# A change to a kernel

A Trainium2 kernel in Tile. Each change is traced through the code before it is run; then its result is given, and at the end why.

## The inputs

From the reference program:

~~~python
D_MODEL = 1024
BATCH = 1
SEQ = 512
DEPTH = 2
HEAD_DIM = 64
D_MIX = D_MODEL
N_HEADS_A = 4
N_HEADS_B = 4
N_HEADS_C = D_MIX // HEAD_DIM - N_HEADS_A - N_HEADS_B
ROPE_DIM = HEAD_DIM // 4
ROPE_THETA = 500000.0
MOBA_BLOCK = 256
MOBA_TOPK = 3
DSA_TOPK = 256
IDX_HEADS = 8
IDX_DIM = 64
Q_BLOCK = 128
D_FF = 2816
N_MOD = 9
RMS_EPS = 1e-6
NEG = -1e30
kernel_name = "hymba_style_moba_dsa_stickbreaking_macaron"
SPLIT_SIZES = (N_HEADS_A * HEAD_DIM, N_HEADS_A * HEAD_DIM, N_HEADS_A * HEAD_DIM,
               N_HEADS_B * HEAD_DIM, N_HEADS_B * HEAD_DIM, N_HEADS_B * HEAD_DIM,
               IDX_HEADS * IDX_DIM, IDX_DIM, IDX_HEADS,
               N_HEADS_C * HEAD_DIM, N_HEADS_C * HEAD_DIM, N_HEADS_C * HEAD_DIM)
D_IN = sum(SPLIT_SIZES)
_drawn_inputs = setup_inputs
def setup_inputs(seed: int = 0) -> dict:
    key = jax.random.key(seed)
    ks = jax.random.split(key, 12)
    f32 = jnp.float32
    x = jax.random.normal(ks[0], (BATCH, SEQ, D_MODEL), f32)
    c = jax.random.normal(ks[1], (BATCH, D_MODEL), f32)
    w_ada = jax.random.normal(ks[2], (DEPTH, D_MODEL, N_MOD * D_MODEL), f32) * D_MODEL ** -0.5
    b_ada = 0.01 * jax.random.normal(ks[3], (DEPTH, N_MOD * D_MODEL), f32)
    norm_g = 1.0 + 0.02 * jax.random.normal(ks[4], (DEPTH, 3, D_MODEL), f32)
    w_in = jax.random.normal(ks[5], (DEPTH, D_MODEL, D_IN), f32) * D_MODEL ** -0.5
    qk_g = 1.0 + 0.02 * jax.random.normal(ks[6], (DEPTH, 4, HEAD_DIM), f32)
    out_g = 1.0 + 0.02 * jax.random.normal(ks[7], (DEPTH, D_MIX), f32)
    w_out = jax.random.normal(ks[8], (DEPTH, D_MIX, D_MODEL), f32) * D_MIX ** -0.5
    ffn_w1 = jax.random.normal(ks[9], (DEPTH, 2, D_MODEL, D_FF), f32) * D_MODEL ** -0.5
    ffn_w3 = jax.random.normal(ks[10], (DEPTH, 2, D_MODEL, D_FF), f32) * D_MODEL ** -0.5
    ffn_w2 = jax.random.normal(ks[11], (DEPTH, 2, D_FF, D_MODEL), f32) * D_FF ** -0.5
    return {"x": x, "c": c, "w_ada": w_ada, "b_ada": b_ada, "norm_g": norm_g, "w_in": w_in,
            "qk_g": qk_g, "out_g": out_g, "w_out": w_out, "ffn_w1": ffn_w1,
            "ffn_w3": ffn_w3, "ffn_w2": ffn_w2}
def setup_inputs(seed=0):
    import zlib
    import numpy as np
    out = dict(_drawn_inputs(seed))
    spreads = {}
    factors = {'b_ada': 2.696, 'norm_g': 2.812, 'qk_g': 8.0, 'out_g': 3.873}
    for name, (base, spread) in spreads.items():
        noise = np.random.default_rng([zlib.crc32(name.encode()), seed]).standard_normal(out[name].shape)
        drawn = base * np.exp(spread * noise) if base else spread * noise
        out[name] = __import__('jax').numpy.asarray(drawn.astype(out[name].dtype))
    for name, factor in factors.items():
        out[name] = (out[name] * factor).astype(out[name].dtype)
    return out
~~~

## The kernel

This version passes the check below. Lines that stand in the diff are not repeated here, as marked.

~~~python
from contextlib import ExitStack
import numpy as np
import concourse.bass as bass
import concourse.tile as tile
from concourse import mybir
F32 = mybir.dt.float32
F32R = mybir.dt.float32r
I32 = mybir.dt.int32
AF = mybir.ActivationFunctionType
# ... lines 10 to 16 stand in the diff
D = 1024
KC = D // P
FF = 2816
NF = FF // P
HALF = NF // 2
DEPTH = 2
NMOD = 9
HD = 64
RD = 16
EPS = 1e-6
NEG = -1e30
TAKEN = -3e38
TOPK = 128
# ... lines 30 to 39 stand in the diff
        for fc in range(hf * HALF, (hf + 1) * HALF):
            for w in ("ffn_w1", "ffn_w3"):
                yield [(w, (l, f), k, ((fc * P, (fc + 1) * P),)) for k in range(KC)]
        flat = [("ffn_w2", (l, f), k, ((m * P, (m + 1) * P),))
                for m in range(KC) for k in range(hf * HALF, (hf + 1) * HALF)]
        for i in range(0, len(flat), 8):
            yield flat[i:i + 8]
def cols_blocks(l, ranges):
    n = sum(b - a for a, b in ranges)
    per = 1024 // n
    for k in range(0, KC, per):
        yield [("w_in", (l,), kk, ranges) for kk in range(k, min(k + per, KC))]
MIX_GROUPS = {
    "qi0": ((QI, QI + 256),),
    "qi1": ((QI + 256, QI + 512),),
    "kiv": ((KI, KI + 72), (VC, VC + 256)),
    "vc": ((VC + 256, VC + 512),),
    "va": ((VA, VA + 256),),
    "vb": ((VB, VB + 256),),
}
for _j in range(2):
    MIX_GROUPS["qka%d" % _j] = ((QA + _j * P, QA + (_j + 1) * P), (KA + _j * P, KA + (_j + 1) * P))
    MIX_GROUPS["qkb%d" % _j] = ((QB + _j * P, QB + (_j + 1) * P), (KB + _j * P, KB + (_j + 1) * P))
for _j in range(4):
    MIX_GROUPS["qc%d" % _j] = ((QC + _j * P, QC + (_j + 1) * P),)
    MIX_GROUPS["kc%d" % _j] = ((KCC + _j * P, KCC + (_j + 1) * P),)
MIX_ORDER = ["kiv", "qi0", "qi1", "qc0", "kc0", "qc1", "kc1", "qc2", "kc2", "vc", "qc3", "kc3",
             "qka0", "va", "qka1", "qkb0", "vb", "qkb1"]
# ... lines 68 to 74 stand in the diff
    for l in range(DEPTH):
        out += list(ffn_blocks(l, 0))
        out += list(mix_blocks(l))
        out += list(ffn_blocks(l, 1))
    return out
PIECES = weight_pieces()
class Net:
    def __init__(self, tc, ctx, io):
        self.tc, self.nc, self.ctx, self.io = tc, tc.nc, ctx, io
        self.n = 0
        self.cp = ctx.enter_context(tc.tile_pool(name="consts", bufs=1))
# ... lines 86 to 92 stand in the diff
    def name(self, s):
        self.n += 1
        return "%s_%d" % (s, self.n)
    def t(self, pool, tag, shape, dt=F32, bufs=1):
        return pool.tile(shape, dt, tag=tag, name=self.name(tag), bufs=bufs)
    def setup(self):
# ... lines 99 to 106 stand in the diff
        self.qkg = ld("qkg", [P, DEPTH, 4, HD], io["qk_g"])
        self.rope = ld("rope", [P, 2, NT, RD], io["rope"])
# ... lines 109 to 121 stand in the diff
        self.piece += 1
        blocks = PIECES[self.piece]
        n = sum(sum(b - a for a, b in blk[3]) for blk in blocks)
        raw = self.t(self.wp, "raw", [P, 1024], bufs=3)
        nc.sync.dma_start(raw[:, :n], self.io["w"][self.piece, :, :n])
        hi = self.t(self.wp, "whi", [P, 1024], F32R, bufs=4)
        lo = self.t(self.wp, "wlo", [P, 1024], F32R, bufs=4)
        nc.scalar.copy(hi[:, :n], raw[:, :n])
        nc.vector.tensor_sub(lo[:, :n], raw[:, :n], hi.bitcast(F32)[:, :n])
        c = 0
        for blk in blocks:
            w = sum(b - a for a, b in blk[3])
            self.queue.append((blk, hi[:, c:c + w], lo[:, c:c + w]))
            c += w
    def weight(self, *key):
        if not self.queue:
            self.load_piece()
        blk, hi, lo = self.queue.pop(0)
        assert blk == key, (blk, key)
        return hi, lo
    def mm3(self, out, l, r, start, stop, **kw):
        mm = self.nc.tensor.matmul
        mm(out, l[0], r[0], start=start, stop=False, **kw)
        mm(out, l[0], r[1], start=False, stop=False, **kw)
        mm(out, l[1], r[0], start=False, stop=stop, **kw)
    def rsqrt(self, ss, shape, inv):
        nc = self.nc
        mk = lambda tag: self.t(self.sp, "%s%d" % (tag, int(np.prod(shape[1:]))), shape, bufs=2)
        v, y, u = mk("rv"), mk("ry"), mk("ru")
        nc.vector.tensor_scalar(v, ss, inv, EPS, op0=ALU.mult, op1=ALU.add)
        nc.vector.tensor_scalar(y.bitcast(I32), v.bitcast(I32), -0.5, float(0x5F3759DF),
                                op0=ALU.mult, op1=ALU.add)
        for _ in range(3):
            nc.vector.tensor_mul(u, y, y)
            nc.vector.scalar_tensor_tensor(u, u, -0.5, v, op0=ALU.mult, op1=ALU.mult)
            nc.vector.scalar_tensor_tensor(y, u, 1.5, y, op0=ALU.add, op1=ALU.mult)
        return y
    def ada(self, l, v):
        nc, fp = self.nc, self.fp
        acc = self.t(fp, "adacc", [P, D], bufs=1)
        for k in range(KC):
            if k == KC // 2:
                yield
            w = self.t(fp, "adaw", [P, D], bufs=3)
            nc.sync.dma_start(w, self.io["w_ada"][l, k * P:(k + 1) * P, v * D:(v + 1) * D])
            s = self.silc[:, k:k + 1]
            if k == 0:
                nc.vector.tensor_scalar(acc, w, s, None, op0=ALU.mult)
            else:
                nc.vector.scalar_tensor_tensor(acc, w, s, acc, op0=ALU.mult, op1=ALU.add)
        m = self.cp.tile([P, KC], F32, name="mod_%d_%d" % (l, v))
        for b in range(2):
            ps = self.t(self.ps, "b", [P, 4, P], bufs=8)
            for i in range(4):
                j = 4 * b + i
                nc.tensor.transpose(ps[:, i, :], acc[:, j * P:(j + 1) * P], self.ident)
            nc.vector.tensor_reduce(m[:, 4 * b:4 * b + 4], ps, axis=AX.X, op=ALU.add)
        nc.vector.tensor_add(m, m, self.bada[:, l, v, :])
        kind = v % 3
        if kind == 1:
            nc.vector.scalar_tensor_tensor(m, m, 1.0, self.normg[:, l * 3 + v // 3, :],
                                           op0=ALU.add, op1=ALU.mult)
        elif v in (2, 8):
            nc.vector.tensor_scalar(m, m, 0.5, None, op0=ALU.mult)
        self.mod[l, v] = m
        yield
    def ada_all(self, items):
        for l, v in items:
            yield from self.ada(l, v)
    def norm_begin(self):
        self.nacc = self.t(self.fp, "nacc", [P, S], bufs=1)
    def norm_add(self, m):
        nc = self.nc
        if m == 0:
            nc.scalar.activation(self.nacc, self.x[m], AF.Square)
        else:
            sq = self.t(self.fp, "nsq", [P, S], bufs=2)
            nc.scalar.activation(sq, self.x[m], AF.Square)
            nc.vector.tensor_add(self.nacc, self.nacc, sq)
    def norm_end(self, l, i):
        nc = self.nc
        ss = self.t(self.ps, "b", [P, NT, 2], bufs=8)
        for t in range(NT):
            nc.tensor.matmul(ss[:, t, :], self.nacc[:, t * P:(t + 1) * P], self.ones2,
                             start=True, stop=True)
# ... lines 207 to 214 stand in the diff
            tt = self.t(self.fp, "nt", [P, S], bufs=2)
            nc.vector.scalar_tensor_tensor(tt, self.x[k], a[:, k:k + 1], bc,
                                           op0=ALU.mult, op1=ALU.mult)
            hi = self.t(self.hp, "hh", [P, S], F32R, bufs=8)
            lo = self.t(self.hp, "hl", [P, S], F32R, bufs=8)
            nc.scalar.activation(hi, tt, AF.Identity, bias=b[:, k:k + 1])
            nc.vector.scalar_tensor_tensor(lo, tt, b[:, k:k + 1], hi.bitcast(F32),
                                           op0=ALU.add, op1=ALU.subtract)
            self.h.append((hi, lo))
    def ffn(self, l, f, filler):
        nc = self.nc
        for hf in range(2):
            g = []
            for fc in range(hf * HALF, (hf + 1) * HALF):
                pp = []
                for w in ("ffn_w1", "ffn_w3"):
                    ps = self.t(self.ps, "b", [P, S], bufs=8)
                    for k in range(KC):
                        wt = self.weight(w, (l, f), k, ((fc * P, (fc + 1) * P),))
                        self.mm3(ps, wt, self.h[k], k == 0, k == KC - 1)
                    pp.append(ps)
                sl = self.t(self.fp, "sil", [P, S], bufs=2)
                nc.scalar.activation(sl, pp[0], AF.Silu)
                gf = self.t(self.fp, "gf", [P, S], bufs=2)
                nc.vector.tensor_mul(gf, sl, pp[1])
                hi = self.t(self.fp, "gh", [P, S], F32R, bufs=HALF + 3)
                lo = self.t(self.fp, "gl", [P, S], F32R, bufs=HALF + 3)
                nc.scalar.copy(hi, gf)
                nc.vector.tensor_sub(lo, gf, hi.bitcast(F32))
                g.append((hi, lo))
                next(filler, None)
            gate = self.mod[l, 2 if f == 0 else 8]
            if hf == 1:
                self.norm_begin()
            for m in range(KC):
                ps = self.t(self.ps, "b", [P, S], bufs=8)
                for j in range(HALF):
                    wt = self.weight("ffn_w2", (l, f), hf * HALF + j, ((m * P, (m + 1) * P),))
                    self.mm3(ps, wt, g[j], j == 0, j == HALF - 1)
                nc.vector.scalar_tensor_tensor(self.x[m], ps, gate[:, m:m + 1], self.x[m],
                                               op0=ALU.mult, op1=ALU.add)
                if hf == 1:
                    yield m
    def open_ffn(self, es):
# ... lines 259 to 266 stand in the diff
        ws = [self.weight("w_in", (l,), k, rng) for k in range(KC)]
        for t in tiles:
            ps = self.t(self.pb, "b", [P, S], bufs=2)
            tok = slice(t * P, (t + 1) * P)
            for k in range(KC):
                hk = (self.h[k][0][:, tok], self.h[k][1][:, tok])
                self.mm3(ps[:, :n], hk, ws[k], k == 0, k == KC - 1)
            evac(t, ps)
    def proj_feat(self, l, grp):
        rng = MIX_GROUPS[grp]
        ps = self.t(self.pb, "b", [P, S], bufs=2)
# ... lines 278 to 290 stand in the diff
        n = len(tiles)
        ts = slice(tiles[0], tiles[-1] + 1)
        half = RD // 2
        bc = lambda i, s: self.rope[:, i, ts, None, s].to_broadcast([P, n, heads, s.stop - s.start])
        a = self.t(self.mp, "rl", [P, n, heads, RD], bufs=2)
        b = self.t(self.mp, "rl", [P, n, heads, RD], bufs=2)
        nc.vector.tensor_mul(a, x[:, :, :, 0:RD], bc(0, slice(0, RD)))
        nc.vector.tensor_mul(b[:, :, :, 0:half], x[:, :, :, half:RD], bc(1, slice(0, half)))
        nc.vector.tensor_mul(b[:, :, :, half:RD], x[:, :, :, 0:half], bc(1, slice(half, RD)))
        nc.vector.tensor_add(x[:, :, :, 0:RD], a, b)
    def to_feat(self, src, tiles):
        ps = self.t(self.pb, "b", [P, S], bufs=2)
        for t in tiles:
            self.nc.tensor.transpose(ps[:, t * P:(t + 1) * P], src(t), self.ident)
        lo = tiles[0] * P
        nc = self.nc
        hi_t = self.t(self.mp, "qk", [P, S], F32R, bufs=10)
        lo_t = self.t(self.mp, "qk", [P, S], F32R, bufs=10)
        nc.scalar.copy(hi_t[:, lo:], ps[:, lo:])
# ... lines 310 to 420 stand in the diff
            nc.scalar.copy(ki[:, t, 0, :], ps[:, 0:HD])
            nc.scalar.copy(self.wi[:, t, :], ps[:, HD:HD + NIH])
            for i, j in enumerate((4, 5)):
                c = HD + NIH + i * P
                self.put_v(self.v[j], t, ps[:, c:c + P])
        self.proj_tok(l, "kiv", range(NT), evac)
        self.do_rope(ki[:, :, 0:1, :], 1, list(range(NT)))
        nc.vector.tensor_copy(ki[:, :, 1, :], ki[:, :, 0, :])
        yield
        yield self.to_feat(lambda t: ki[:, t, :, :].rearrange("p a b -> p (a b)"), range(NT))
    def index_q(self, l, g):
        nc = self.nc
        tiles = range(1, NT)
        raw = self.t(self.mp, "tok", [P, NT, 256], bufs=2)
        self.proj_tok(l, "qi%d" % g, tiles, lambda t, ps: nc.scalar.copy(raw[:, t, :], ps[:, :256]))
# ... lines 436 to 461 stand in the diff
        for _ in range(TOPK // 8):
            m8 = self.t(self.sp, "m8", [P, 8], bufs=2)
            nc.vector.max(m8, sc)
            nc.vector.match_replace(sc, m8, sc, TAKEN)
        nc.vector.tensor_scalar(sc, sc, TAKEN / 2, NEG, op0=ALU.is_gt, op1=ALU.mult)
    def gains(self, l, gi):
        nc = self.nc
        g = self.t(self.mp, "gq", [P, 2, 2, HD], bufs=1)
        src = lambda i: self.qkg[:, l, gi + i, None, :].to_broadcast([P, 2, HD])
        nc.gpsimd.tensor_scalar(g[:, 0], src(0), HD ** -0.5, None, op0=ALU.mult)
        nc.gpsimd.tensor_copy(g[:, 1], src(1))
        return g.rearrange("p a h d -> p (a h) d")
    def qk_ab(self, l, grp, gains):
        nc, mp = self.nc, self.mp
        raw = self.t(mp, "tok", [P, NT, 256], bufs=2)
        ss = self.t(mp, "qss", [P, NT, 4], bufs=2)
        def evac(t, ps):
            nc.scalar.copy(raw[:, t, :], ps[:, :256])
            sq = self.t(mp, "rl", [P, 256], bufs=2)
            nc.scalar.activation(sq, ps[:, :256], AF.Square)
            nc.vector.tensor_reduce(ss[:, t, :], sq.rearrange("p (h d) -> p h d", d=HD),
                                    axis=AX.X, op=ALU.add)
        self.proj_tok(l, grp, range(NT), evac)
        y = self.rsqrt(ss, [P, NT, 4], 1.0 / HD)
        for t in range(NT):
            r3 = raw[:, t, :].rearrange("p (h d) -> p h d", d=HD)
            nc.vector.tensor_mul(r3, r3, y[:, t, :, None].to_broadcast([P, 4, HD]))
            nc.vector.tensor_mul(r3, r3, gains)
        self.do_rope(raw.rearrange("p t (h d) -> p t h d", d=HD), 4, list(range(NT)))
        yield
        yield [self.to_feat(lambda t: raw[:, t, j * P:(j + 1) * P], range(NT)) for j in range(2)]
    def qk_c(self, l, j):
        nc = self.nc
        ps = self.proj_feat(l, "qc%d" % j)
        q = [self.t(self.mp, "qk", [P, S], F32R, bufs=10) for _ in range(2)]
        nc.scalar.activation(q[0], ps, AF.Copy, scale=HD ** -0.5)
        nc.vector.scalar_tensor_tensor(q[1], ps, HD ** -0.5, q[0].bitcast(F32),
                                       op0=ALU.mult, op1=ALU.subtract)
        return q, self.split(self.proj_feat(l, "kc%d" % j), "qk", S, 10)
    def v_pairs(self, l, grp, chunks):
        vs = {j: self.new_v() for j in chunks}
        self.proj_tok(l, grp, range(NT), lambda t, ps: [
            self.put_v(vs[j], t, ps[:, i * P:(i + 1) * P]) for i, j in enumerate(chunks)])
        self.v.update(vs)
    def mix(self, l):
        nc, tc = self.nc, self.tc
        self.o, self.score = {}, {}
        causal = lambda t: self.causal[:, S - P * (t + 1):]
        sparse = lambda t: causal(t) if t == 0 else self.score[t]
        with ExitStack() as es:
            self.mp = es.enter_context(tc.tile_pool(name=self.name("mp"), bufs=1))
            self.p3 = es.enter_context(tc.tile_pool(name=self.name("p3"), bufs=1, space=PSUM))
# ... lines 514 to 519 stand in the diff
            g0 = self.index_q(l, 0)
            next(g0)
            kf = next(gk)
            g1 = self.index_q(l, 1)
            next(g1)
# ... lines 525 to 603 stand in the diff
            self.norm_add(m)
        for _ in self.ada_all([(0, 0), (0, 1)]):
            pass
        self.norm_end(0, 0)
        for l in range(DEPTH):
            fill = self.ada_all([(0, v) for v in range(2, NMOD)] if l == 0 else [(1, 8)])
# ... lines 610 to 625 stand in the diff
            fill = self.ada_all([] if last else [(1, v) for v in range(NMOD - 1)])
            for m in self.ffn(l, 1, fill):
                if last:
                    nc.scalar.dma_start(io["out"][:, m, :], self.x[m])
                else:
                    self.norm_add(m)
            if not last:
                self.norm_end(l + 1, 0)
        es.close()
        assert self.piece == len(PIECES) - 1 and not self.queue
def constants():
    pos = np.arange(S, dtype=np.float32)
    inv = (np.float32(500000.0) ** (-np.arange(0, RD, 2, dtype=np.float32) / np.float32(RD))).astype(np.float32)
    ang = pos[:, None] * inv[None, :]
    cos, sin = np.cos(ang).astype(np.float32), np.sin(ang).astype(np.float32)
    rope = np.stack([np.concatenate([cos, cos], 1), np.concatenate([-sin, sin], 1)])
    rope = np.ascontiguousarray(rope.reshape(2, NT, P, RD).transpose(2, 0, 1, 3))
    m = np.zeros((P, 6, P), np.float32)
    i = np.arange(P)
    m[:, 0] = np.eye(P)
    m[:, 1] = np.where(i[:, None] >= i[None, :], -1.0, 0.0)
    m[:, 2] = -1.0
    m[:, 3] = np.where(i[:, None] >= i[None, :], NEG, 0.0)
    m[:, 4] = np.where(i[None, :] > i[:, None], NEG, 0.0)
    m[:, 5, 0:2] = 1.0
    m[:64, 5, 2] = 1.0
    m[64:, 5, 3] = 1.0
    return {"rope": rope, "cmat": m}
def lay_out(x, c, w_ada, b_ada, norm_g, w_in, qk_g, out_g, w_out, ffn_w1, ffn_w3, ffn_w2):
    src = {"w_in": w_in, "w_out": w_out, "ffn_w1": ffn_w1, "ffn_w3": ffn_w3, "ffn_w2": ffn_w2}
    w = np.zeros((len(PIECES), P, 1024), np.float32)
    for i, blocks in enumerate(PIECES):
        o = 0
        for name, idx, k, ranges in blocks:
            a = src[name][idx]
            for c0, c1 in ranges:
                w[i, :, o:o + c1 - c0] = a[k * P:(k + 1) * P, c0:c1]
                o += c1 - c0
    feat = lambda a: np.ascontiguousarray(
        np.moveaxis(a.reshape(*a.shape[:-1], -1, P), -1, 0))
    return {
        "x": np.ascontiguousarray(x[0].T.reshape(KC, P, S).transpose(1, 0, 2)),
        "c": np.ascontiguousarray(c[0].reshape(KC, P).T),
        "w_ada": w_ada,
        "b_ada": feat(b_ada).reshape(P, DEPTH, NMOD, KC),
        "norm_g": feat(norm_g).reshape(P, DEPTH * 3, KC),
        "out_g": feat(out_g),
        "qk_g": np.ascontiguousarray(np.broadcast_to(qk_g[None], (P,) + qk_g.shape)),
        "w": w,
        **constants(),
    }
def build(nc, arrays):
    io = {n: nc.dram_tensor("in_%s_dram" % n, a.shape, F32, kind="ExternalInput").ap()
          for n, a in arrays.items()}
    io["out"] = nc.dram_tensor("out_0_dram", (P, KC, S), F32, kind="ExternalOutput").ap()
    with tile.TileContext(nc) as tc, ExitStack() as ctx:
        Net(tc, ctx, io).run()
def kernel(**inputs):
    import concourse.bacc as bacc
    from concourse.bass_utils import run_bass_kernel_spmd
    arrays = lay_out(**{n: np.asarray(a) for n, a in inputs.items()})
    nc = bacc.Bacc("TRN2", target_bir_lowering=False, num_devices=1)
    build(nc, arrays)
    r = run_bass_kernel_spmd(nc, [{"in_%s_dram" % n: np.ascontiguousarray(a) for n, a in arrays.items()}],
                             core_ids=[0])
    o = r.results[0]["out_0_dram"]
    return np.ascontiguousarray(o.transpose(1, 0, 2).reshape(D, S).T)[None]
~~~

## The check

Each version is built for the chip and then run in the instruction-level simulator with its race detector on. The run must end, and the outputs must be finite and agree with the reference within bounds. A version can fail by a data race, a semaphore race, a deadlock, NaN or inf, wrong values, a read of memory that it has not written, or a refusal by the build. The simulator fills memory that was never written with NaN and refuses most reads of bytes that still belong to an earlier tile. Tile gives a tile its slot at its first write; tiles of one tag take their slots in the order in which the code first writes them, while other ready work may be reordered; a deadlock over slots is found when the kernel is built.

## Change 1, to the kernel above

~~~diff
--- before.py
+++ after.py
@@ -10,7 +10,6 @@
 ALU = mybir.AluOpType
 AX = mybir.AxisListType
 PSUM = bass.MemoryType.PSUM
-DRAM = bass.MemoryType.DRAM
 P = 128
 S = 512
 NT = S // P
@@ -30,10 +29,18 @@
 NIH = 8
 QA, KA, VA, QB, KB, VB, QI, KI, QC, KCC, VC, DIN = (
     0, 256, 512, 768, 1024, 1280, 1536, 2048, 2120, 2632, 3144, 3656)
-BLK = [(0, 0, 512), (1, 512, 384), (3, 896, 128), (2, 1024, 256)]
-OFF = {c: o for c, o, _ in BLK}
-WID = {c: w for c, _, w in BLK}
-TOT = 1280
+KEY_UNITS = [
+    [(0, 0, 0, 256), (1, 0, 256, 256), (0, 1, 512, 128), (1, 1, 640, 128)],
+    [(0, 0, 0, 256), (0, 1, 256, 256), (0, 2, 512, 256), (0, 3, 768, 128)],
+    [(1, 0, 0, 256), (1, 1, 256, 256), (1, 2, 512, 256), (1, 3, 768, 128)],
+]
+QUERY_UNITS = [
+    [(0, 1, 0, 256), (1, 1, 256, 256), (0, 0, 512, 128), (1, 0, 640, 128)],
+    [(0, 3, 0, 512), (0, 2, 512, 384)],
+    [(1, 3, 0, 512), (1, 2, 512, 384)],
+]
+WIDTH = [768, 896, 896]
+UW = 896
 OUT_ORDER = [4, 5, 6, 7, 0, 1, 2, 3]
 def ffn_blocks(l, f):
     for hf in range(2):
@@ -68,7 +75,10 @@
 def mix_blocks(l):
     for g in MIX_ORDER:
         yield from cols_blocks(l, MIX_GROUPS[g])
-    for k in OUT_ORDER:
+    flat = [("w_out", (l,), k, ((m * P, (m + 1) * P),)) for m in range(KC) for k in OUT_ORDER[:6]]
+    for i in range(0, len(flat), 8):
+        yield flat[i:i + 8]
+    for k in OUT_ORDER[6:]:
         yield [("w_out", (l,), k, ((0, D),))]
 def weight_pieces():
     out = []
@@ -86,7 +96,7 @@
         self.wp = ctx.enter_context(tc.tile_pool(name="weights", bufs=1))
         self.hp = ctx.enter_context(tc.tile_pool(name="acts", bufs=1))
         self.sp = ctx.enter_context(tc.tile_pool(name="tiny", bufs=1))
-        self.dp = ctx.enter_context(tc.tile_pool(name="spill", bufs=1, space=DRAM))
+        self.x = [self.t(self.cp, "x", [P, S], bufs=KC) for _ in range(KC)]
         self.piece = -1
         self.queue = []
         self.setup()
@@ -99,8 +109,8 @@
         nc, cp, io = self.nc, self.cp, self.io
         ld = lambda nm, shape, src: (lambda x: (nc.sync.dma_start(x, src), x)[1])(cp.tile(shape, F32, name=nm))
         self.cvec = ld("cvec", [P, KC], io["c"])
-        self.cmat = ld("cmat", [P, 6, P], io["cmat"])
-        self.ident = self.cmat[:, 0, :]
+        self.ident = ld("ident", [P, P], io["cmat"][:, 0, :])
+        self.ones = ld("ones", [P, 4], io["cmat"][:, 5, 0:4])
         self.normg = ld("normg", [P, DEPTH * 3, KC], io["norm_g"])
         self.bada = ld("bada", [P, DEPTH, NMOD, KC], io["b_ada"])
         self.outg = ld("outg", [P, DEPTH, KC], io["out_g"])
@@ -109,13 +119,15 @@
         self.silc = cp.tile([P, KC], F32, name="silc")
         nc.scalar.activation(self.silc, self.cvec, AF.Silu)
         self.rmat = cp.tile([P, 4, P], F32R, name="rmat")
-        nc.vector.tensor_copy(self.rmat, self.cmat[:, 0:4, :])
+        for i in range(4):
+            m = self.t(self.wp, "raw", [P, P], bufs=3)
+            nc.sync.dma_start(m, io["cmat"][:, i, :])
+            nc.vector.tensor_copy(self.rmat[:, i, :], m)
         self.identr, self.tri, self.nones, self.maskc = (self.rmat[:, i, :] for i in range(4))
-        self.ones2 = self.cmat[:, 5, 0:2]
-        self.bones = self.cmat[:, 5, 2:4]
+        self.ones2, self.bones = self.ones[:, 0:2], self.ones[:, 2:4]
         self.causal = cp.tile([P, S], F32, name="causal")
-        nc.gpsimd.memset(self.causal, 0.0)
-        nc.gpsimd.tensor_copy(self.causal[:, S - P:], self.cmat[:, 4, :])
+        nc.gpsimd.memset(self.causal[:, :S - P], 0.0)
+        nc.sync.dma_start(self.causal[:, S - P:], io["cmat"][:, 4, :])
         self.mod = {}
     def load_piece(self):
         nc = self.nc
@@ -207,8 +219,8 @@
         y = self.rsqrt(ss[:, :, 0], [P, NT], 1.0 / D)
         bc = self.t(self.ps, "b", [P, S], bufs=8)
         for t in range(NT):
-            nc.tensor.matmul(bc[:, t * P:(t + 1) * P], y[:, t:t + 1].to_broadcast([P, P]),
-                             self.ident, start=True, stop=True)
+            nc.tensor.transpose(bc[:, t * P:(t + 1) * P], y[:, t:t + 1].to_broadcast([P, P]),
+                                self.ident)
         a, b = self.mod[l, 3 * i + 1], self.mod[l, 3 * i]
         self.h = []
         for k in range(KC):
@@ -259,8 +271,6 @@
         tc = self.tc
         self.fp = es.enter_context(tc.tile_pool(name=self.name("fp"), bufs=1))
         self.ps = es.enter_context(tc.tile_pool(name=self.name("ps"), bufs=1, space=PSUM))
-    def new_x(self):
-        self.x = [self.t(self.fp, "x", [P, S], bufs=8) for _ in range(KC)]
     def proj_tok(self, l, grp, tiles, evac):
         rng = MIX_GROUPS[grp]
         n = sum(b - a for a, b in rng)
@@ -278,13 +288,13 @@
         for k in range(KC):
             self.mm3(ps, self.weight("w_in", (l,), k, rng), self.h[k], k == 0, k == KC - 1)
         return ps
-    def split(self, src, tag, width, bufs, pool=None, shape=None):
-        nc = self.nc
-        pool = pool or self.mp
-        hi = self.t(pool, tag, shape or [P, width], F32R, bufs=bufs)
-        lo = self.t(pool, tag, shape or [P, width], F32R, bufs=bufs)
-        nc.scalar.copy(hi[:, :width], src)
-        nc.vector.tensor_sub(lo[:, :width], src, hi.bitcast(F32)[:, :width])
+    def split(self, src, tag, width, bufs):
+        nc = self.nc
+        n = src.shape[-1]
+        hi = self.t(self.mp, tag, [P, width], F32R, bufs=bufs)
+        lo = self.t(self.mp, tag, [P, width], F32R, bufs=bufs)
+        nc.scalar.copy(hi[:, :n], src)
+        nc.vector.tensor_sub(lo[:, :n], src, hi.bitcast(F32)[:, :n])
         return hi, lo
     def do_rope(self, x, heads, tiles):
         nc = self.nc
@@ -310,111 +320,115 @@
         nc.vector.tensor_sub(lo_t[:, lo:], ps[:, lo:], hi_t.bitcast(F32)[:, lo:])
         return hi_t, lo_t
     def new_v(self):
-        nc = self.nc
-        out = []
-        for _ in range(2):
-            v = self.t(self.mp, "v", [P, NT, 192], F32R, bufs=8)
-            nc.gpsimd.memset(v.bitcast(F32)[:, :, 64:128], 0.0)
-            out.append(v)
-        return out
+        return [self.t(self.mp, "v", [P, NT, P], F32R, bufs=8) for _ in range(2)]
     def put_v(self, v, t, ps):
-        nc = self.nc
-        pair = lambda ap: ap[:, t, :].rearrange("p (a b) -> p a b", b=64)[:, 0:3:2, :]
-        src = ps.rearrange("p (a b) -> p a b", b=64)
-        nc.scalar.copy(pair(v[0]), src)
-        nc.vector.tensor_sub(pair(v[1]), src, pair(v[0].bitcast(F32)))
-    def pv(self, ops, v, e, att, first, last):
-        cs = slice(64 * e, 64 * e + 128)
-        for c in range(NT):
-            o, w = OFF[c], WID[c]
-            vt = (v[0][:, c, cs], v[1][:, c, cs])
-            at = (att[0][:, o:o + w], att[1][:, o:o + w])
-            self.mm3(ops[:, c * P:], vt, at, first and c == 0, last and c == NT - 1,
-                     skip_group_check=True)
-    def finish_pair(self, l, chunk, v, heads):
-        nc = self.nc
-        z = heads[1][0]
-        ops = z[:, 0:S]
+        self.nc.scalar.copy(v[0][:, t, :], ps)
+        self.nc.vector.tensor_sub(v[1][:, t, :], ps, v[0].bitcast(F32)[:, t, :])
+    def unit_out(self, pair, u, z, att):
+        nc = self.nc
+        v = self.v[pair]
+        if u == 0:
+            self.o[pair] = self.t(self.mp, "osb", [P, S], bufs=5)
         for e in range(2):
-            self.pv(ops, v, e, heads[e][1], e == 0, e == 1)
-        o = self.t(self.mp, "osb", [P, S], bufs=6)
-        sq = self.t(self.mp, "of", [P, S], bufs=2)
-        nc.scalar.copy(o, ops)
-        nc.scalar.activation(sq, ops, AF.Square)
-        ss = z[:, S:S + 2 * NT].rearrange("p (t e) -> p t e", e=2)
+            blocks = [b for b in KEY_UNITS[u] if b[0] == e]
+            if not blocks:
+                continue
+            base = 512 * e if u == 0 else 0
+            ops = z[:, base:base + 256]
+            for i, (_, c, o, w) in enumerate(blocks):
+                self.mm3(ops[:, 256 - w:], (v[0][:, c, :], v[1][:, c, :]),
+                         (att[0][:, o:o + w], att[1][:, o:o + w]), i == 0, i == len(blocks) - 1,
+                         skip_group_check=True)
+            hs = slice(64 * e, 64 * e + 64)
+            nc.scalar.copy(self.o[pair][hs, 256 * (u > 0):256 * (u > 0) + 256], ops[hs])
+    def finish_pair(self, l, pair):
+        nc = self.nc
+        o = self.o[pair]
+        sq = self.t(self.mp, "of", [P, S], bufs=1)
+        nc.scalar.activation(sq, o, AF.Square)
+        f = self.t(self.pb, "b", [P, S], bufs=2)
+        ss = f[:, 0:2 * NT].rearrange("p (t e) -> p t e", e=2)
         for t in range(NT):
             nc.tensor.matmul(ss[:, t, :], sq[:, t * P:(t + 1) * P], self.bones, start=True, stop=True)
         y = self.rsqrt(ss, [P, NT, 2], 1.0 / HD)
-        yb = self.t(self.mp, "of", [P, NT, 2, HD], bufs=2)
+        yb = self.t(self.mp, "yb", [P, NT, 2, HD], bufs=1)
         nc.vector.tensor_copy(yb, y[:, :, :, None].to_broadcast([P, NT, 2, HD]))
-        bc = ops
         for t in range(NT):
-            nc.tensor.matmul(bc[:, t * P:(t + 1) * P], yb[:, t].rearrange("p a b -> p (a b)"),
-                             self.ident, start=True, stop=True)
-        nc.vector.scalar_tensor_tensor(o, o, self.outg[:, l, chunk:chunk + 1], bc,
+            nc.tensor.transpose(f[:, t * P:(t + 1) * P], yb[:, t].rearrange("p a b -> p (a b)"),
+                                self.ident)
+        nc.vector.scalar_tensor_tensor(o, o, self.outg[:, l, pair:pair + 1], f,
                                        op0=ALU.mult, op1=ALU.mult)
-        self.o[chunk] = o
-    def stick(self, q, k, e):
-        nc = self.nc
-        hs = slice(64 * e, 64 * e + 64)
-        z = self.t(self.p3, "z", [P, 1536], bufs=2)
-        for c, o, w in BLK:
-            kt = (k[0][hs, c * P:(c + 1) * P], k[1][hs, c * P:(c + 1) * P])
-            qt = (q[0][hs, c * P:], q[1][hs, c * P:])
-            self.mm3(z[:, o:o + w], kt, qt, c != 3, False, skip_group_check=True)
-            nc.tensor.matmul(z[:, o:o + P], self.identr, self.maskc, start=False, stop=True,
-                             skip_group_check=True)
-        zz = z[:, :TOT]
-        t = self.t(self.mp, "tf", [P, TOT], bufs=2)
+    def new_z(self):
+        return self.t(self.p3, "z", [P, 1024], bufs=3)
+    def stick(self, pair, q, k, u):
+        nc = self.nc
+        blocks, n = KEY_UNITS[u], WIDTH[u]
+        last = 2 if u == 0 else 4
+        z = self.new_z()
+        for e, c, o, w in blocks:
+            hs = slice(64 * e, 64 * e + 64)
+            q0 = last * P - w
+            self.mm3(z[:, o:o + w], (k[0][hs, c * P:(c + 1) * P], k[1][hs, c * P:(c + 1) * P]),
+                     (q[0][hs, q0:last * P], q[1][hs, q0:last * P]), o % 512 == 0, False,
+                     skip_group_check=True)
+            if q0 == c * P:
+                nc.tensor.matmul(z[:, o:o + P], self.identr, self.maskc, start=False, stop=True,
+                                 skip_group_check=True)
+        zz = z[:, :n]
+        t = self.t(self.mp, "tf", [P, 1024], bufs=3)[:, :n]
         nc.scalar.activation(t, zz, AF.Abs)
         nc.scalar.activation(t, t, AF.Exp, scale=-1.0)
         nc.scalar.activation(t, t, AF.Ln, bias=1.0)
         nc.vector.scalar_tensor_tensor(t, zz, 0.0, t, op0=ALU.max, op1=ALU.add)
-        sp = self.split(t, "att", TOT, 6)
-        for c, o, w in BLK:
-            for c2 in range(c, NT):
-                o2, w2 = OFF[c2], WID[c2]
+        sp = self.split(t, "att", UW, 8)
+        for e, c, o, w in blocks:
+            later = [b for b in blocks if b[0] == e and b[1] >= c]
+            for _, c2, o2, w2 in later:
                 for i in range(2):
                     nc.tensor.matmul(z[:, o + w - w2:o + w], self.tri if c2 == c else self.nones,
                                      sp[i][:, o2:o2 + w2], start=False,
-                                     stop=(c2 == NT - 1 and i == 1), skip_group_check=True)
+                                     stop=(c2 == later[-1][1] and i == 1), skip_group_check=True)
         nc.scalar.activation(t, zz, AF.Exp)
-        return z, self.split(t, "att", TOT, 6)
-    def softmax(self, q, k, e, bias):
-        nc = self.nc
-        hs = slice(64 * e, 64 * e + 64)
-        z = self.t(self.p3, "z", [P, 1536], bufs=2)
-        sm = self.t(self.mp, "tf", [P, TOT], bufs=2)
-        mx = self.t(self.sp, "mx", [P, NT], bufs=2)
-        su = self.t(self.sp, "su", [P, NT], bufs=2)
-        for b, o, n in BLK:
-            t = NT - 1 - b
+        self.unit_out(pair, u, z, self.split(t, "att", UW, 8))
+    def soft_scores(self, q, k, u, bias):
+        nc = self.nc
+        blocks = QUERY_UNITS[u]
+        z = self.new_z()
+        sm = self.t(self.mp, "tf", [P, 1024], bufs=3)
+        mx = self.t(self.sp, "mx", [P, NT], bufs=3)
+        su = self.t(self.sp, "su", [P, NT], bufs=3)
+        nm = self.t(self.sp, "nm", [P, NT], bufs=3)
+        for e, t, o, n in blocks:
+            hs = slice(64 * e, 64 * e + 64)
             ts = slice(t * P, (t + 1) * P)
             self.mm3(z[:, o:o + n], (q[0][hs, ts], q[1][hs, ts]), (k[0][hs, :n], k[1][hs, :n]),
-                     b != 3, True, skip_group_check=True)
-        for b, o, n in BLK:
-            t = NT - 1 - b
+                     o % 512 == 0, True, skip_group_check=True)
+        for i, (e, t, o, n) in enumerate(blocks):
             nc.vector.tensor_tensor_reduce(sm[:, o:o + n], z[:, o:o + n], bias(t), 1.0, TAKEN,
-                                           op0=ALU.add, op1=ALU.max, accum_out=mx[:, t:t + 1])
-        nm = self.t(self.sp, "nm", [P, NT], bufs=2)
-        nc.vector.tensor_scalar(nm, mx, -1.0, None, op0=ALU.mult)
-        for b, o, n in BLK:
-            t = NT - 1 - b
-            nc.scalar.activation(sm[:, o:o + n], sm[:, o:o + n], AF.Exp, bias=nm[:, t:t + 1],
-                                 accum_out=su[:, t:t + 1])
-        nc.vector.reciprocal(su, su)
-        pt = self.t(self.p3, "z", [P, 1536], bufs=2)
-        for b, o, n in BLK:
-            t = NT - 1 - b
-            s = sm[:, o:o + n]
-            nc.vector.tensor_scalar(s, s, su[:, t:t + 1], None, op0=ALU.mult)
+                                           op0=ALU.add, op1=ALU.max, accum_out=mx[:, i:i + 1])
+        nb = len(blocks)
+        nc.vector.tensor_scalar(nm[:, :nb], mx[:, :nb], -1.0, None, op0=ALU.mult)
+        for i, (e, t, o, n) in enumerate(blocks):
+            nc.scalar.activation(sm[:, o:o + n], sm[:, o:o + n], AF.Exp, bias=nm[:, i:i + 1],
+                                 accum_out=su[:, i:i + 1])
+        nc.vector.reciprocal(su[:, :nb], su[:, :nb])
+        for i, (e, t, o, n) in enumerate(blocks):
+            nc.vector.tensor_scalar(sm[:, o:o + n], sm[:, o:o + n], su[:, i:i + 1], None,
+                                    op0=ALU.mult)
+        return sm
+    def soft_out(self, pair, u, sm):
+        last = 2 if u == 0 else 4
+        koff = {(e, c): (o, w) for e, c, o, w in KEY_UNITS[u]}
+        z = self.new_z()
+        for e, t, o, n in QUERY_UNITS[u]:
             for c in range(t + 1):
-                oo = OFF[c] + (t - c) * P
-                nc.tensor.transpose(pt[:, oo:oo + P], s[:, c * P:(c + 1) * P], self.ident)
-        return pt, self.split(pt[:, :TOT], "att", TOT, 6)
+                ko, w = koff[e, c]
+                oo = ko + w - (last - t) * P
+                self.nc.tensor.transpose(z[:, oo:oo + P], sm[:, o + c * P:o + (c + 1) * P], self.ident)
+        self.unit_out(pair, u, z, self.split(z[:, :WIDTH[u]], "att", UW, 8))
     def index_k(self, l):
         nc, mp = self.nc, self.mp
-        ki = self.t(mp, "ki", [P, NT, 2, HD], bufs=1)
+        ki = self.t(mp, "tok", [P, NT, 2, HD], bufs=2)
         self.wi = self.t(mp, "wi", [P, NT, NIH], bufs=1)
         self.v = {j: self.new_v() for j in (4, 5)}
         def evac(t, ps):
@@ -436,26 +450,26 @@
         self.do_rope(raw[:, 1:].rearrange("p t (h d) -> p t h d", d=HD), 4, list(tiles))
         yield
         yield [self.to_feat(lambda t: raw[:, t, j * P:(j + 1) * P], tiles) for j in range(2)]
-    def index_head(self, head, hs, qf, kf):
-        nc = self.nc
-        tiles = range(1, NT)
-        z = self.t(self.p3, "z", [P, 1536], bufs=2)
-        r = self.t(self.mp, "tf", [P, TOT], bufs=2)
-        for b, o, n in BLK:
-            t = NT - 1 - b
-            if t in tiles:
+    def index_heads(self, heads, qf, kf):
+        units = [[(h, 1, 256 * i, 256) for i, h in enumerate(heads)]]
+        units += [[(h, 3, 0, 512), (h, 2, 512, 384)] for h in heads]
+        nc = self.nc
+        for blocks in units:
+            n = blocks[-1][2] + blocks[-1][3]
+            z = self.new_z()
+            r = self.t(self.mp, "tf", [P, 1024], bufs=3)
+            for h, t, o, w in blocks:
+                hs = slice(64 * (h % 2), 64 * (h % 2) + 64)
                 ts = slice(t * P, (t + 1) * P)
-                self.mm3(z[:, o:o + n], (qf[0][hs, ts], qf[1][hs, ts]),
-                         (kf[0][hs, :n], kf[1][hs, :n]), True, True)
-        for sl in (slice(0, 896), slice(1024, TOT)):
-            nc.scalar.activation(r[:, sl], z[:, sl], AF.Relu)
-        for b, o, n in BLK:
-            t = NT - 1 - b
-            if t in tiles:
+                qt = qf[h // 2]
+                self.mm3(z[:, o:o + w], (qt[0][hs, ts], qt[1][hs, ts]),
+                         (kf[0][hs, :w], kf[1][hs, :w]), o % 512 == 0, True, skip_group_check=True)
+            nc.scalar.activation(r[:, :n], z[:, :n], AF.Relu)
+            for h, t, o, w in blocks:
                 sc = self.score[t]
                 nc.vector.scalar_tensor_tensor(
-                    sc, r[:, o:o + n], self.wi[:, t, head:head + 1],
-                    self.causal[:, S - n:] if head == 0 else sc, op0=ALU.mult, op1=ALU.add)
+                    sc, r[:, o:o + w], self.wi[:, t, h:h + 1],
+                    self.causal[:, S - w:] if h == 0 else sc, op0=ALU.mult, op1=ALU.add)
     def topk(self, t):
         nc = self.nc
         sc = self.score[t]
@@ -514,6 +528,7 @@
             self.pb = es.enter_context(tc.tile_pool(name=self.name("pb"), bufs=1, space=PSUM))
             for t in range(1, NT):
                 self.score[t] = self.t(self.mp, "sc%d" % t, [P, P * (t + 1)], bufs=1)
+            tc.keep_in_program_order(nc.scalar.preload_act_table_set("natural_log_exp_and_others"))
             qk = {}
             gk = self.index_k(l)
             next(gk)
@@ -525,79 +540,99 @@
             qf = next(g0)
             qk[4] = self.qk_c(l, 0)
             qf += next(g1)
-            for i in range(NIH):
-                self.index_head(i, slice(64 * (i % 2), 64 * (i % 2) + 64), qf[i // 2], kf)
-            def stick_pair(c):
-                return [self.stick(*qk[c], e) for e in range(2)]
-            def soft_pair(c):
-                return [self.softmax(*qk[c], e, causal if c < 2 else sparse) for e in range(2)]
-            def finish(c, zs):
-                self.finish_pair(l, c, self.v[c], zs)
-            zs = stick_pair(4)
-            finish(4, zs)
+            self.index_heads(range(4), qf, kf)
+            self.index_heads(range(4, 8), qf, kf)
+            def sticks(c):
+                for u in range(3):
+                    self.stick(c, *qk[c], u)
+            def softs(c):
+                bias = causal if c < 2 else sparse
+                prev = None
+                for u in range(3):
+                    sm = self.soft_scores(*qk[c], u, bias)
+                    if prev:
+                        self.soft_out(c, *prev)
+                    prev = (u, sm)
+                self.soft_out(c, *prev)
+            def finish(c):
+                self.finish_pair(l, c)
+            sticks(4)
             qk[5] = self.qk_c(l, 1)
-            zs = stick_pair(5)
-            finish(5, zs)
+            sticks(5)
+            finish(4)
             qk[6] = self.qk_c(l, 2)
             self.v_pairs(l, "vc", (6, 7))
-            zs = stick_pair(6)
-            finish(6, zs)
+            sticks(6)
+            finish(5)
             qk[7] = self.qk_c(l, 3)
             ga = self.gains(l, 0)
             a0 = self.qk_ab(l, "qka0", ga)
             next(a0)
-            zs = stick_pair(7)
-            finish(7, zs)
+            sticks(7)
+            finish(6)
             self.v_pairs(l, "va", (0, 1))
             qk[0] = next(a0)
             a1 = self.qk_ab(l, "qka1", ga)
             next(a1)
-            zs = soft_pair(0)
-            finish(0, zs)
+            softs(0)
+            finish(7)
             gb = self.gains(l, 2)
             b0 = self.qk_ab(l, "qkb0", gb)
             next(b0)
             qk[1] = next(a1)
-            zs = soft_pair(1)
-            finish(1, zs)
+            softs(1)
             self.v_pairs(l, "vb", (2, 3))
+            finish(0)
             qk[2] = next(b0)
             b1 = self.qk_ab(l, "qkb1", gb)
             next(b1)
             for t in range(1, NT):
                 self.topk(t)
-            zs = soft_pair(2)
-            finish(2, zs)
+            softs(2)
+            finish(1)
             qk[3] = next(b1)
-            zs = soft_pair(3)
-            finish(3, zs)
             oo = {}
-            for c in OUT_ORDER:
-                hi = self.t(self.hp, "hh", [P, S], F32R, bufs=8)
-                lo = self.t(self.hp, "hl", [P, S], F32R, bufs=8)
-                nc.scalar.copy(hi, self.o[c])
-                nc.vector.tensor_sub(lo, self.o[c], hi.bitcast(F32))
-                oo[c] = (hi, lo)
+            for c in OUT_ORDER[:6]:
+                oo[c] = self.split_o(c)
+            softs(3)
+            finish(2)
+            self.out_first(l, oo)
+            finish(3)
+            for c in OUT_ORDER[6:]:
+                oo[c] = self.split_o(c)
         return oo
+    def split_o(self, c):
+        nc = self.nc
+        hi = self.t(self.hp, "hh", [P, S], F32R, bufs=8)
+        lo = self.t(self.hp, "hl", [P, S], F32R, bufs=8)
+        nc.scalar.copy(hi, self.o[c])
+        nc.vector.tensor_sub(lo, self.o[c], hi.bitcast(F32))
+        return hi, lo
+    def out_add(self, l, m, ps):
+        self.nc.vector.scalar_tensor_tensor(self.x[m], ps, self.mod[l, 5][:, m:m + 1], self.x[m],
+                                            op0=ALU.mult, op1=ALU.add)
+    def out_first(self, l, oo):
+        for m in range(KC):
+            ps = self.t(self.pb, "b", [P, S], bufs=2)
+            for i, c in enumerate(OUT_ORDER[:6]):
+                wt = self.weight("w_out", (l,), c, ((m * P, (m + 1) * P),))
+                self.mm3(ps, wt, oo[c], i == 0, i == 5)
+            self.out_add(l, m, ps)
     def out_proj(self, l, oo):
-        nc = self.nc
         pss = [self.t(self.ps, "b", [P, S], bufs=8) for _ in range(KC)]
-        for i, c in enumerate(OUT_ORDER):
+        for i, c in enumerate(OUT_ORDER[6:]):
             wh, wl = self.weight("w_out", (l,), c, ((0, D),))
             for m in range(KC):
                 ms = slice(m * P, (m + 1) * P)
-                self.mm3(pss[m], (wh[:, ms], wl[:, ms]), oo[c], i == 0, i == KC - 1)
-        gate = self.mod[l, 5]
+                self.mm3(pss[m], (wh[:, ms], wl[:, ms]), oo[c], i == 0, i == 1)
         self.norm_begin()
         for m in range(KC):
-            nc.vector.scalar_tensor_tensor(self.x[m], pss[m], gate[:, m:m + 1], self.x[m],
-                                           op0=ALU.mult, op1=ALU.add)
+            self.out_add(l, m, pss[m])
             self.norm_add(m)
     def run(self):
         nc, io = self.nc, self.io
         es = ExitStack()
         self.open_ffn(es)
-        self.new_x()
         self.norm_begin()
         for m in range(KC):
             nc.scalar.dma_start(self.x[m], io["x"][:, m, :])
@@ -610,16 +645,10 @@
             for m in self.ffn(l, 0, fill):
                 self.norm_add(m)
             self.norm_end(l, 1)
-            sp = self.dp.tile([P, KC, S], F32, name=self.name("xs"))
-            for m in range(KC):
-                nc.sync.dma_start(sp[:, m, :], self.x[m])
             es.close()
             oo = self.mix(l)
             es = ExitStack()
             self.open_ffn(es)
-            self.new_x()
-            for m in range(KC):
-                nc.sync.dma_start(self.x[m], sp[:, m, :])
             self.out_proj(l, oo)
             self.norm_end(l, 2)
             last = l == DEPTH - 1
~~~

### Trace

1. Hunks in order.
- `DRAM`, `dp`, `new_x` and the spill and reload go; `x` moves to pool `consts`, bufs=KC.
- `KEY_UNITS`, `QUERY_UNITS`, `WIDTH`, `UW` replace `BLK`.
- `mix_blocks`: 48 narrow `w_out` blocks, then two wide ones.
- `setup`: `ident`, `ones`, `rmat` (through tag "raw") and `causal` are loaded separately.
- `norm_end`: the broadcast matmul becomes a transpose.
- `split`: width comes from `src`.
- `v` becomes [P,NT,P]; `unit_out` is new; "osb" bufs 6→5; `finish_pair` uses a `pb` tile, "of" bufs=1, new "yb".
- "z" becomes [P,1024] bufs=3; `stick`, `soft_scores`, `soft_out`, `index_heads` work on units; "att" bufs=8, "tf" bufs=3; `ki` joins "tok".
- `mix`: table preload, `finish` delayed by one pair, `split_o`, `out_first`; `out_proj` takes two chunks.

2. PSUM space: "z" is 4 KiB, so 2 banks × 3 = 6, and `pb` "b" takes 2. The total is 8 banks. It fits.

3. Row tiles in one bank. With `hs = slice(64 * e, 64 * e + 64)`, e=0 reads partitions 0–63 and e=1 reads 64–127, two different row tiles. In `stick` with u=0, the blocks are (e0, columns 0:256) and (e1, columns 256:512), both in bank 0 of one `z`. Then (e0, 512:640) and (e1, 640:768) are both in bank 1. All write 128 output partitions.
- Does anything stand between the last `mm3` matmul of one row tile and the first of the other? In `stick`, u=0 gives last=2. Block (0,0,0,256) has q0=0=c·P, so the full-K matmul `self.identr, self.maskc` follows. Block (1,0) has it too. For c=1, q0=128=c·P, so it follows again. The two row tiles are therefore not adjacent here, though only queue order separates them.
- In `soft_scores` with u=0: `(0, 1, 0, 256), (1, 1, 256, 256)`. Three matmuls from partitions 0–63 write z[:,0:256], and three from partitions 64–127 write z[:,256:512] directly after, in the same bank, with nothing between them. (0,0,512,128) and (1,0,640,128) repeat this in bank 1.
- In `index_heads(range(4))`, the first unit is h=0 at column 0, h=1 at 256, h=2 at 512, h=3 at 768. `hs` alternates with h%2, so bank 0 gets rows 0–63 and then 64–127 back to back, and bank 1 likewise.
- The Trainium skill, "PSUM — Partial Sum Buffer", states that different row tiles may not access one bank at the same time, that software must synchronise them, and that such writes raise the collision error. The Trainium skill, "TensorE: Matmul & The Clock Gate", states that matmuls on distinct row groups run concurrently, starting a few ns apart. Tile gives two TensorE instructions queue order only, and disjoint columns carry no data dependence. The old code gave each head its own `z`. No line closes this: it is a bank conflict, first met in `index_heads` of layer 0.

4. Slots of "osb", bufs=5. First writes occur in the order 4,5,6,7,0,1,2,3, in `unit_out` at u=0. The last reader of each is `split_o`. Pair 1 is the sixth tile, so it needs o[4] released, which needs `split_o(4)` to write new "hh" and "hl" tiles (bufs=8).
- All eight "hh" slots hold `self.h[k]` until the last projection, "qkb1", issued by `next(b1)`. That projection needs a "tok" slot, a `pb` slot and the weights in order.
- Weights: "vb" precedes "qkb1". "v" has bufs=8, two tiles a pair. v[4], v[5], v[6], v[7] fill it; v[0], v[1] take the slots of 4 and 5; v[2], v[3] take those of 6 and 7, freed after `sticks(7)`. None of this depends on `softs(1)`.
- "tok", bufs=2: order is ki, qi0, qi1, a0, a1, b0, b1. b1 needs a1 released, that is `to_feat` for qk[1], written before `softs(1)`.
- `to_feat` for qk[1] needs "qk" slots. Order: kf 2, qf 4, qk[4] 4 (10 full), qf 4 more. This is the passing sequence: the second qf group waits for slots. Both `index_heads` read kf and qf, and heads 0–3 free qf[0..1] without the second group. "z" order puts `index_heads(range(4))` first, so those four slots come free. `h // 2` indexes qf correctly.
- `pb` order before the b1 projection: b0 projection, qk[1], vb projection, `finish(0)`, qk[2], b1 projection. `finish(0)` needs o[0], the fifth slot, which is available. qk[2] needs four "qk" slots: qk[0] is freed after `softs(0)`, qk[1] holds four, so room exists.
- So the b1 projection can finish without o[1]; `split_o(4)` then runs and frees the slot. o[2] needs o[5] freed and o[3] needs o[6] freed, by the same route. `finish(1)` precedes qk[3] on `pb` and only needs o[1]. No cycle arises, provided the scheduler moves ready work ahead, which it may.

5. "hh" after h: eight `split_o` tiles take eight slots, read by `out_first` and `out_proj`. `out_first` holds 6 weight blocks per m from pieces of 8, consumed in order; keys match `flat` (m outer, k inner). The 48 blocks make 6 pieces. `out_add` adds gate × partial sum twice, which is linear and correct.

6. Written bits in `stick`. With u=1, blocks lie at 0, 256, 512, 768 with start at `o % 512 == 0`. The first start clears bank 0, so block 256 overwrites; the same holds in bank 1. All columns 0:896 are then set, and the cumulative matmuls accumulate. For c=0, q0=512−256=256≠0, so no mask; c=2 has q0=256, masked; c=3 has q0=384, masked. Targets `o + w - w2:o + w` align on the last query, each within a bank.

7. `unit_out` reuses `z` after `split` has read it. For u=0, e=0 uses bank 0 and e=1 uses base 512; the first block has w=256 and start=True, the second adds into the last 128 columns. `ops[hs]` picks the head's 64 features, on the same partitions as o. Columns 0:256 come from u=0, and 256:512 from u=1 (e=0) and u=2 (e=1), so o is fully written before `finish_pair`.

8. `soft_out`, u=0: t=1, c=0 gives oo=ko+128; t=1, c=1 gives ko+0; t=0, c=0 gives ko+0. Both heads cover 0:768. For u=1: t=3 gives 128, 384, 640, 768; t=2 gives 0, 256, 512. That covers 0:896 fully. "tf" has at most two live `sm` of 3 slots.

9. `finish_pair`: `ss` in f[:,0:8] is read by `rsqrt` before y exists, so the transposes overwrite it later; they cover all 512 columns. The transposes in `norm_end` and here equal the former in.T @ ident; a step-0 source was already an operand. `causal` is covered by the memset of 0:384 and the DMA of 384:512. `x` is written by DMA in `run` before any read.

10. SBUF: `x` adds 16 KiB during `mix`, while "v" drops 8 KiB, "att" goes 30→28 KiB, `cmat`, `ki` and one "osb" slot shrink, "tf" goes 10→12. The total is not formed here. The definitions of `keep_in_program_order` and `preload_act_table_set` are not printed.

11. Weighing. Indices, written bits and slot orders close. Space and the new calls stay unsettled. The fault shown by the printed lines is step 3: adjacent matmuls of two row tiles into one PSUM bank, unsynchronised, first in `index_heads`, again in `soft_scores`. The forecast is a bank conflict reported as a data race.

Verdict before the run: it fails with a data race (chance of passing: 25 in 100).

### Result

The version failed with a data race.

~~~text
PsumBankConflict: PSUM bank conflict (core 0): PE WRITE(z_612_3376) and the earlier PE WRITE(z_612_3376) both use PSUM bank 0, partitions 0-31, and nothing orders them: the earlier instruction is PE instruction #1980 and engine PE is only synchronized with PE instructions through #1952. PSUM collision: two Tensor Engine matmuls from different row tiles (stationary operands at SBUF partitions 0 and 64, tiling mode 64x128) write the same PSUM bank quadrant (partitions 0-127 and 0-127) without ordering. The PE array runs different row tiles of one tiling mode concurrently; on trn2 this is NRT error 1004 (PSUM_COLLISION) at 4 or more fp32 columns per matmul and silently wrong sums at 1-2 columns.
Prior Instruction I-3380 :  PE Matmult out=[dt.float32@z_612_3376_set:[[1024, 128], [1, 256]]] in=[dt.float32r@qk_574_3173_set:[[512, 64], [1, 256]], dt.float32r@qk_590_3279_set+128:[[512, 64], [1, 128]]] start_tensor_calc=False stop_tensor_calc=True tile_size=(64, 128) tile_position=(0, 0) 
Current Instruction I-3381 :  PE Matmult out=[dt.float32@z_612_3376_set+256:[[1024, 128], [1, 256]]] in=[dt.float32r@qk_574_3173_set+32768:[[512, 64], [1, 256]], dt.float32r@qk_589_3278_set+32896:[[512, 64], [1, 128]]] start_tensor_calc=False stop_tensor_calc=False tile_size=(64, 128) tile_position=(64, 0) 
~~~

## Trying a fix

Step 3 found this fault. I-3380 and I-3381 are adjacent t=1 matmuls of index_heads into z_612_3376, bank 0: h=0 from partition 0, columns 0:256, and h=1 from partition 64, columns 256:512. Separate banks per head half also mend stick and soft_scores at u=0.

~~~diff
--- before.py
+++ after.py
@@ -31,14 +31,14 @@
     0, 256, 512, 768, 1024, 1280, 1536, 2048, 2120, 2632, 3144, 3656)
 KEY_UNITS = [
-    [(0, 0, 0, 256), (1, 0, 256, 256), (0, 1, 512, 128), (1, 1, 640, 128)],
+    [(0, 0, 0, 256), (0, 1, 256, 128), (1, 0, 512, 256), (1, 1, 768, 128)],
     [(0, 0, 0, 256), (0, 1, 256, 256), (0, 2, 512, 256), (0, 3, 768, 128)],
     [(1, 0, 0, 256), (1, 1, 256, 256), (1, 2, 512, 256), (1, 3, 768, 128)],
 ]
 QUERY_UNITS = [
-    [(0, 1, 0, 256), (1, 1, 256, 256), (0, 0, 512, 128), (1, 0, 640, 128)],
+    [(0, 1, 0, 256), (0, 0, 256, 128), (1, 1, 512, 256), (1, 0, 768, 128)],
     [(0, 3, 0, 512), (0, 2, 512, 384)],
     [(1, 3, 0, 512), (1, 2, 512, 384)],
 ]
-WIDTH = [768, 896, 896]
+WIDTH = [896, 896, 896]
 UW = 896
 OUT_ORDER = [4, 5, 6, 7, 0, 1, 2, 3]
@@ -375,4 +375,6 @@
                 nc.tensor.matmul(z[:, o:o + P], self.identr, self.maskc, start=False, stop=True,
                                  skip_group_check=True)
+        if u == 0:
+            nc.vector.memset(z[:, 384:512], 0.0)
         zz = z[:, :n]
         t = self.t(self.mp, "tf", [P, 1024], bufs=3)[:, :n]
@@ -426,4 +428,6 @@
                 oo = ko + w - (last - t) * P
                 self.nc.tensor.transpose(z[:, oo:oo + P], sm[:, o + c * P:o + (c + 1) * P], self.ident)
+        if u == 0:
+            self.nc.vector.memset(z[:, 384:512], 0.0)
         self.unit_out(pair, u, z, self.split(z[:, :WIDTH[u]], "att", UW, 8))
     def index_k(self, l):
@@ -452,5 +456,5 @@
         yield [self.to_feat(lambda t: raw[:, t, j * P:(j + 1) * P], tiles) for j in range(2)]
     def index_heads(self, heads, qf, kf):
-        units = [[(h, 1, 256 * i, 256) for i, h in enumerate(heads)]]
+        units = [[(h, 1, 512 * (h % 2) + 256 * (h % 4 // 2), 256) for h in heads]]
         units += [[(h, 3, 0, 512), (h, 2, 512, 384)] for h in heads]
         nc = self.nc
~~~

Partitions 0-63 now write only bank 0 and 64-127 only bank 1 of a shared z, with each bank's first block at start=True. The u=0 gap 384:512 is zeroed before the whole-width reads, and 896 columns still fit "att" and "tf", so no space is added. The new vector write shares bank 0 with matmuls, which Tile orders. The run stopped in the first index unit, so a later hidden fault or wrong value remains the main risk. Chance of passing: 77 in 100.

The patched version passed the check.

The run confirms that the patched version passes the simulated check; it was not run on a chip. The patch cures the fault: within a shared `z`, each bank now takes the 64-partition matmuls of one row tile only, and no wait between matmuls is added. It keeps two heads per u=0 unit but gives up their packed 768 columns: 128 zeroed columns are carried through the whole-width operations. The `stick` and `soft_scores` hunks were not tested alone. Beyond `index_heads`, `soft_scores` and `stick`, no printed line puts two row tiles into one bank of a `z`.

## Why change 1 failed

The message and the Trainium skill, "PSUM — Partial Sum Buffer", give the rule: different row tiles may not write one PSUM bank at the same time, and software must synchronise them. Before the change each head had its own `z`, which kept the two row tiles out of one bank of a `z`. A chip would be harmed: at 256 columns the message and that page give error 1004.

The trace in hindsight. Step 3 decided it. Its second site, `soft_scores` with u=0, is gone in the patched version, as is the shared bank in `stick`; whether either alone trips the check is not run.

The count of step 4, "kf 2, qf 4, qk[4] 4 (10 full)", recounts to 10 and stands. Step 7 says that `unit_out` reuses `z` after `split` has read it. That holds in `soft_out`; in `stick` the last read of `z` is `nc.scalar.activation(t, zz, AF.Exp)`, and `split` reads `t`. The reuse is ordered after that read all the same. Step 10 left the SBUF total and the new calls open. The failing version was built and ran up to the conflict, which settles SBUF space, the preload call and the slot orders of step 4.

Steps 6 to 8 were not reached by the failing run. The patched version keeps the offsets of u=1 and u=2 that they trace, and its pass bears those out. It changes the offsets of u=0, so "Both heads cover 0:768" in step 8 describes only the failing version.

To carry over. When a change packs several 64-partition heads into one PSUM tile, map each block's column offset to its bank of 512 fp32 columns. Matmuls of different row tiles of one tiling mode, here with operands that start at partitions 0 and 64, may write the same partitions of one bank only if a wait or an explicit drain orders them; the wait may come through another engine's access between them, but queue order alone is not enough.
